# Start-up sequence of the encoder kernel: issue of the S5 parameter loads, the first gain row, and early PE activity

A Trainium2 kernel in Tile, reviewed for correctness before it was run.

## The reference

~~~python
import math
import jax, jax.numpy as jnp
from jax import lax
import numpy as np
D_MODEL = 1024
BATCH = 1
SEQ = 256
DEPTH = 2
M_MLSTM = 512
MLSTM_HEADS = 4
MLSTM_HEAD_DIM = M_MLSTM // MLSTM_HEADS
CHUNK = 128
CONV_WIDTH = 5
FORGET_BIAS_LO = 3.0
FORGET_BIAS_HI = 6.0
M_FOURIER = 256
FOURIER_GROUPS = 4
FOURIER_GROUP_DIM = M_FOURIER // FOURIER_GROUPS
M_S5 = 256
S5_GROUP = 16
S5_GROUPS = M_S5 // S5_GROUP
S5_STATE = 64
DT_MIN = 1e-3
DT_MAX = 1e-1
N_BRANCHES = 3
D_FF = 4 * D_MODEL
EPS = 1e-6
OFF_Q = 0
OFF_K = OFF_Q + M_MLSTM
OFF_V = OFF_K + M_MLSTM
OFF_O = OFF_V + M_MLSTM
OFF_IG = OFF_O + M_MLSTM
OFF_FG = OFF_IG + 2 * MLSTM_HEADS
OFF_FOURIER = OFF_FG + 2 * MLSTM_HEADS
OFF_S5 = OFF_FOURIER + M_FOURIER
OFF_GATE = OFF_S5 + M_S5
N_IN = OFF_GATE + N_BRANCHES * D_MODEL
kernel_name = 'hybrid_mlstm_fnet_s5_encoder'
F32 = jnp.float32
def rmsnorm(x, g):
    xf = x.astype(F32)
    y = xf * lax.rsqrt(jnp.mean(xf * xf, axis=-1, keepdims=True) + EPS)
    return y * g.astype(F32)
def centred_dwconv(x, w, b):
    xf = x.astype(F32)
    y = lax.conv_general_dilated(xf, w.astype(F32)[:, None, :], window_strides=(1,), padding='SAME',
                                 dimension_numbers=('NWC', 'WIO', 'NWC'), feature_group_count=xf.shape[-1])
    return y + b.astype(F32)
def mlstm_direction(q, k, v, ig, fg):
    bsz, s, nh, dh = q.shape
    nc = s // CHUNK
    def chunk(t):
        return t.reshape(bsz, nc, CHUNK, nh, -1).transpose(0, 3, 1, 2, 4)
    def chunk_g(t):
        return t.reshape(bsz, nc, CHUNK, nh).transpose(0, 3, 1, 2)
    q = chunk(q) * (dh ** -0.5)
    k = chunk(k)
    v = chunk(v)
    ig = chunk_g(ig)
    logf = jax.nn.log_sigmoid(chunk_g(fg))
    b = jnp.cumsum(logf, axis=-1)
    g = b[..., -1]
    a = g[..., None] - b + ig
    a_max = jnp.max(a, axis=-1)
    w = jnp.exp(a - a_max[..., None])
    c_loc = jnp.einsum('bhcl,bhcle,bhclk->bhcek', w, v, k)
    n_loc = jnp.einsum('bhcl,bhclk->bhck', w, k)
    def step(carry, inp):
        c_st, n_st, m_st = carry
        cl, nl, am, gc = inp
        m_new = jnp.maximum(gc + m_st, am)
        s_old = jnp.exp(gc + m_st - m_new)
        s_new = jnp.exp(am - m_new)
        c_new = s_old[..., None, None] * c_st + s_new[..., None, None] * cl
        n_new = s_old[..., None] * n_st + s_new[..., None] * nl
        return (c_new, n_new, m_new), (c_st, n_st, m_st)
    init = (jnp.zeros((bsz, nh, dh, dh), F32), jnp.zeros((bsz, nh, dh), F32), jnp.zeros((bsz, nh), F32))
    xs = (jnp.moveaxis(c_loc, 2, 0), jnp.moveaxis(n_loc, 2, 0), jnp.moveaxis(a_max, 2, 0), jnp.moveaxis(g, 2, 0))
    _, (c_prev, n_prev, m_prev) = lax.scan(step, init, xs)
    c_prev = jnp.moveaxis(c_prev, 0, 2)
    n_prev = jnp.moveaxis(n_prev, 0, 2)
    m_prev = jnp.moveaxis(m_prev, 0, 2)
    mask = jnp.tril(jnp.ones((CHUNK, CHUNK), dtype=bool))
    d_log = jnp.where(mask, b[..., :, None] - b[..., None, :] + ig[..., None, :], -jnp.inf)
    inter_log = b + m_prev[..., None]
    m_t = jnp.maximum(inter_log, jnp.max(d_log, axis=-1))
    scores = jnp.einsum('bhcld,bhcjd->bhclj', q, k) * jnp.exp(d_log - m_t[..., None])
    inter_w = jnp.exp(inter_log - m_t)
    num = jnp.einsum('bhclj,bhcjd->bhcld', scores, v) + inter_w[..., None] * jnp.einsum('bhcek,bhclk->bhcle', c_prev, q)
    den = jnp.sum(scores, axis=-1) + inter_w * jnp.einsum('bhclk,bhck->bhcl', q, n_prev)
    h = num / jnp.maximum(jnp.abs(den), jnp.exp(-m_t))[..., None]
    return h.transpose(0, 2, 3, 1, 4).reshape(bsz, s, nh, dh)
def mlstm_branch(z_qk, z_v, z_o, z_ig, z_fg, conv_w, conv_b, norm_g):
    bsz, s, _ = z_v.shape
    nh, dh = MLSTM_HEADS, MLSTM_HEAD_DIM
    qk = jax.nn.silu(centred_dwconv(z_qk, conv_w, conv_b))
    q = qk[..., :M_MLSTM].reshape(bsz, s, nh, dh)
    k = qk[..., M_MLSTM:].reshape(bsz, s, nh, dh)
    v = z_v.astype(F32).reshape(bsz, s, nh, dh)
    ig = z_ig.astype(F32)
    fg = z_fg.astype(F32)
    flip = lambda t: jnp.flip(t, axis=1)
    h_fwd = mlstm_direction(q, k, v, ig[..., :nh], fg[..., :nh])
    h_bwd = flip(mlstm_direction(flip(q), flip(k), flip(v), flip(ig[..., nh:]), flip(fg[..., nh:])))
    h = h_fwd + h_bwd
    mu = jnp.mean(h, axis=-1, keepdims=True)
    var = jnp.mean(jnp.square(h - mu), axis=-1, keepdims=True)
    h = ((h - mu) * lax.rsqrt(var + EPS)).reshape(bsz, s, M_MLSTM) * norm_g.astype(F32)
    return h * jax.nn.sigmoid(z_o.astype(F32))
def fourier_branch(z_f):
    bsz, s, _ = z_f.shape
    u = z_f.astype(F32).reshape(bsz, s, FOURIER_GROUPS, FOURIER_GROUP_DIM)
    y = jnp.real(jnp.fft.fft2(u, axes=(1, 3), norm='ortho'))
    return y.reshape(bsz, s, M_FOURIER)
def s5_direction(u, lam_re, lam_im, log_dt, b_re, b_im, c_re, c_im, reverse):
    lam_re = lam_re.astype(F32)
    lam_im = lam_im.astype(F32)
    dt = jnp.exp(log_dt.astype(F32))[:, None]
    mag = jnp.exp(lam_re * dt)
    lb_re = mag * jnp.cos(lam_im * dt)
    lb_im = mag * jnp.sin(lam_im * dt)
    den = lam_re * lam_re + lam_im * lam_im
    f_re = ((lb_re - 1.0) * lam_re + lb_im * lam_im) / den
    f_im = (lb_im * lam_re - (lb_re - 1.0) * lam_im) / den
    b_re = b_re.astype(F32)
    b_im = b_im.astype(F32)
    bb_re = f_re[..., None] * b_re - f_im[..., None] * b_im
    bb_im = f_re[..., None] * b_im + f_im[..., None] * b_re
    bu_re = jnp.einsum('gpc,bsgc->bsgp', bb_re, u)
    bu_im = jnp.einsum('gpc,bsgc->bsgp', bb_im, u)
    a_re = jnp.broadcast_to(lb_re, bu_re.shape)
    a_im = jnp.broadcast_to(lb_im, bu_im.shape)
    def combine(e1, e2):
        a1r, a1i, x1r, x1i = e1
        a2r, a2i, x2r, x2i = e2
        return (a1r * a2r - a1i * a2i, a1r * a2i + a1i * a2r,
                a2r * x1r - a2i * x1i + x2r, a2r * x1i + a2i * x1r + x2i)
    _, _, x_re, x_im = lax.associative_scan(combine, (a_re, a_im, bu_re, bu_im), axis=1, reverse=reverse)
    return jnp.einsum('gcp,bsgp->bsgc', c_re.astype(F32), x_re) - jnp.einsum('gcp,bsgp->bsgc', c_im.astype(F32), x_im)
def s5_branch(z_s, lam_re, lam_im, log_dt, b_re, b_im, c_re, c_im, d_skip, w_glu, b_glu):
    bsz, s, _ = z_s.shape
    u = z_s.astype(F32).reshape(bsz, s, S5_GROUPS, S5_GROUP)
    y = (d_skip.astype(F32) * u
         + s5_direction(u, lam_re[0], lam_im[0], log_dt[0], b_re[0], b_im[0], c_re[0], c_im[0], False)
         + s5_direction(u, lam_re[1], lam_im[1], log_dt[1], b_re[1], b_im[1], c_re[1], c_im[1], True))
    y = jax.nn.gelu(y).reshape(bsz, s, M_S5)
    zz = y @ w_glu.astype(F32) + b_glu.astype(F32)
    return zz[..., :D_MODEL] * jax.nn.sigmoid(zz[..., D_MODEL:])
def setup_inputs(seed: int = 0) -> dict:
    key = jax.random.key(seed)
    ks = jax.random.split(key, 32)
    def nrm(k, shape, scale):
        return jax.random.normal(k, shape, F32) * scale
    fg_bias = jnp.tile(jnp.linspace(FORGET_BIAS_LO, FORGET_BIAS_HI, MLSTM_HEADS, dtype=F32), 2)[None, :]
    b_in = jnp.concatenate([
        nrm(ks[6], (DEPTH, OFF_FG), 0.02),
        fg_bias + nrm(ks[7], (DEPTH, 2 * MLSTM_HEADS), 0.1),
        nrm(ks[8], (DEPTH, N_IN - OFF_FOURIER), 0.02)], axis=-1)
    lam_im0 = jnp.pi * jnp.arange(S5_STATE, dtype=F32)
    return {
        'x': jax.random.normal(ks[0], (BATCH, SEQ, D_MODEL), F32),
        'g_mix_pre': 1.0 + nrm(ks[1], (DEPTH, D_MODEL), 0.02),
        'g_mix_post': 1.0 + nrm(ks[2], (DEPTH, D_MODEL), 0.02),
        'g_ffn_pre': 1.0 + nrm(ks[3], (DEPTH, D_MODEL), 0.02),
        'g_ffn_post': 1.0 + nrm(ks[4], (DEPTH, D_MODEL), 0.02),
        'w_in': nrm(ks[5], (DEPTH, D_MODEL, N_IN), D_MODEL ** -0.5),
        'b_in': b_in,
        'conv_w': nrm(ks[9], (DEPTH, CONV_WIDTH, 2 * M_MLSTM), CONV_WIDTH ** -0.5),
        'conv_b': nrm(ks[10], (DEPTH, 2 * M_MLSTM), 0.02),
        'mlstm_norm_g': 1.0 + nrm(ks[11], (DEPTH, M_MLSTM), 0.02),
        'w_up_mlstm': nrm(ks[12], (DEPTH, M_MLSTM, D_MODEL), M_MLSTM ** -0.5),
        'w_up_fourier': nrm(ks[13], (DEPTH, M_FOURIER, D_MODEL), M_FOURIER ** -0.5),
        's5_lam_re': -0.5 + nrm(ks[14], (DEPTH, 2, S5_GROUPS, S5_STATE), 0.01),
        's5_lam_im': lam_im0 + nrm(ks[15], (DEPTH, 2, S5_GROUPS, S5_STATE), 0.01),
        's5_log_dt': jax.random.uniform(ks[16], (DEPTH, 2, S5_GROUPS), F32, math.log(DT_MIN), math.log(DT_MAX)),
        's5_b_re': nrm(ks[17], (DEPTH, 2, S5_GROUPS, S5_STATE, S5_GROUP), (2 * S5_GROUP) ** -0.5),
        's5_b_im': nrm(ks[18], (DEPTH, 2, S5_GROUPS, S5_STATE, S5_GROUP), (2 * S5_GROUP) ** -0.5),
        's5_c_re': nrm(ks[19], (DEPTH, 2, S5_GROUPS, S5_GROUP, S5_STATE), S5_STATE ** -0.5),
        's5_c_im': nrm(ks[20], (DEPTH, 2, S5_GROUPS, S5_GROUP, S5_STATE), S5_STATE ** -0.5),
        's5_d': nrm(ks[21], (DEPTH, S5_GROUPS, S5_GROUP), 1.0),
        'w_glu': nrm(ks[22], (DEPTH, M_S5, 2 * D_MODEL), M_S5 ** -0.5),
        'b_glu': nrm(ks[23], (DEPTH, 2 * D_MODEL), 0.02),
        'w_out': nrm(ks[24], (DEPTH, D_MODEL, D_MODEL), D_MODEL ** -0.5),
        'w_ffn1': nrm(ks[25], (DEPTH, D_MODEL, D_FF), D_MODEL ** -0.5),
        'w_ffn2': nrm(ks[26], (DEPTH, D_FF, D_MODEL), D_FF ** -0.5),
    }
def reference(x, g_mix_pre, g_mix_post, g_ffn_pre, g_ffn_post, w_in, b_in, conv_w, conv_b, mlstm_norm_g,
              w_up_mlstm, w_up_fourier, s5_lam_re, s5_lam_im, s5_log_dt, s5_b_re, s5_b_im, s5_c_re, s5_c_im,
              s5_d, w_glu, b_glu, w_out, w_ffn1, w_ffn2):
    bsz, s, _ = x.shape
    for l in range(DEPTH):
        h = rmsnorm(x, g_mix_pre[l])
        z = h @ w_in[l].astype(F32) + b_in[l].astype(F32)
        y_m = mlstm_branch(z[..., OFF_Q:OFF_V], z[..., OFF_V:OFF_O], z[..., OFF_O:OFF_IG],
                           z[..., OFF_IG:OFF_FG], z[..., OFF_FG:OFF_FOURIER],
                           conv_w[l], conv_b[l], mlstm_norm_g[l]) @ w_up_mlstm[l].astype(F32)
        y_f = fourier_branch(z[..., OFF_FOURIER:OFF_S5]) @ w_up_fourier[l].astype(F32)
        y_s = s5_branch(z[..., OFF_S5:OFF_GATE], s5_lam_re[l], s5_lam_im[l], s5_log_dt[l], s5_b_re[l], s5_b_im[l],
                        s5_c_re[l], s5_c_im[l], s5_d[l], w_glu[l], b_glu[l])
        gates = jax.nn.sigmoid(z[..., OFF_GATE:]).reshape(bsz, s, N_BRANCHES, D_MODEL)
        mixed = gates[..., 0, :] * y_m + gates[..., 1, :] * y_f + gates[..., 2, :] * y_s
        x = x + rmsnorm(mixed @ w_out[l].astype(F32), g_mix_post[l]).astype(x.dtype)
        h = rmsnorm(x, g_ffn_pre[l])
        f = jnp.square(jax.nn.relu(h @ w_ffn1[l].astype(F32))) @ w_ffn2[l].astype(F32)
        x = x + rmsnorm(f, g_ffn_post[l]).astype(x.dtype)
    return x
_drawn_inputs = setup_inputs
def setup_inputs(seed=0):
    import zlib
    import numpy as np
    out = dict(_drawn_inputs(seed))
    spreads = {}
    factors = {'g_mix_post': 2.877,
     'g_ffn_pre': 3.336,
     'g_ffn_post': 9.834,
     'conv_b': 5.992,
     'mlstm_norm_g': 5.03,
     's5_lam_re': 200.0,
     'b_glu': 4.798,
     's5_lam_im': 63.848,
     's5_log_dt': 64.0,
     's5_b_re': 64.0,
     's5_b_im': 64.0,
     's5_c_re': 64.0,
     's5_c_im': 64.0}
    for name, (base, spread) in spreads.items():
        noise = np.random.default_rng([zlib.crc32(name.encode()), seed]).standard_normal(out[name].shape)
        drawn = base * np.exp(spread * noise) if base else spread * noise
        out[name] = __import__('jax').numpy.asarray(drawn.astype(out[name].dtype))
    for name, factor in factors.items():
        out[name] = (out[name] * factor).astype(out[name].dtype)
    return out
~~~

## The kernel before

This version passed the check below.

Parts that the change does not touch are left out, as marked.

~~~python
import math
from contextlib import ExitStack
import numpy as np
import concourse.bass as bass
import concourse.tile as tile
from concourse import mybir
from concourse._compat import with_exitstack
F32 = mybir.dt.float32
F32R = mybir.dt.float32r
AF = mybir.ActivationFunctionType
ALU = mybir.AluOpType
P = 128
D = 1024
S = 256
NT = S // P
DEPTH = 2
NK = D // P
NH = 4
DH = 128
M_ML = NH * DH
M_FO = 256
FO_DIM = 64
M_S5 = 256
GC = 16
NG = M_S5 // GC
NST = 64
NGP = NG // 2
D_FF = 4 * D
EPS = 1e-6
OFF_Q = 0
OFF_V = 2 * M_ML
OFF_O = OFF_V + M_ML
OFF_IG = OFF_O + M_ML
OFF_FG = OFF_IG + 2 * NH
OFF_FO = OFF_FG + 2 * NH
OFF_S5 = OFF_FO + M_FO
OFF_GATE = OFF_S5 + M_S5
N_IN = OFF_GATE + 3 * D
NIGF = OFF_S5 - OFF_IG
LT = 4
JN = S // LT
HF = S // 2 + 1
CW = 5
TAIL = 4
MIX_TICK = (2.3, 2.5)
FFN_TICK = 1.0
FFN_SKIP = 6
MIX_SHARE = ((2.0, 1.0), (1.0, 2.0))
MEET = (("l0h0lh0l0Pl1hh1ll11ll", "hl0h0hlh0l0hPl1h1llll11l"), "hl0h0llP0101h11")
# ... lines 50 to 55 left out
MAGIC = 12582912.0
SIN_MAX = 3.1415925
SIN_TURN = 6.2831850
ROOT_D = math.sqrt(D)
GELU_C = math.sqrt(2.0 / math.pi)
C_ID, C_LE, C_GE, C_CD, C_SD, C_CS = 0, 128, 256, 384, 512, 640
C_JT = C_CS + NT * S
C_M2 = C_JT + JN
C_M8 = C_M2 + 4
C_HP = C_M8 + 2
C_E32 = C_HP + 1
NCST = C_E32 + 32
# ... lines 68 to 92 left out
ROWS = [("s5b", 2), ("qkb", 8), ("ob", 4), ("gb", 24), ("cw", 40), ("cb", 8), ("ng", 4),
        ("bg", 16), ("s5d", 2)]
ROFF = {}
# ... lines 96 to 99 left out
NROW = _o
@with_exitstack
def encoder_kernel(ctx: ExitStack, tc: tile.TileContext, a: dict, out: bass.AP):
    nc = tc.nc
    PSUM = bass.MemoryType.PSUM
    DRAM = bass.MemoryType.DRAM
    cp = ctx.enter_context(tc.tile_pool(name="cp", bufs=1))
    wp = ctx.enter_context(tc.tile_pool(name="wp", bufs=5))
    bp = ctx.enter_context(tc.tile_pool(name="bp", bufs=3))
    tp = ctx.enter_context(tc.tile_pool(name="tp", bufs=8))
    sp = ctx.enter_context(tc.tile_pool(name="sp", bufs=2))
    mmp = ctx.enter_context(tc.tile_pool(name="mmp", bufs=4, space=PSUM))
    accp = ctx.enter_context(tc.tile_pool(name="accp", bufs=2, space=PSUM))
    dp = ctx.enter_context(tc.tile_pool(name="dp", bufs=2, space=DRAM))
# ... lines 114 to 117 left out
    def mm_ps():
        return mmp.tile([P, 512], F32, tag="mm", name=nm("mm"))
    def acc_ps(which):
        return accp.tile([P, 512], F32, tag=f"acc{which}", name=nm("acc"))
    def ring(which, shape, dt=F32):
        return bp.tile(shape, dt, tag=f"ring{which}", name=nm(f"ring{which}"))
    def t1k(shape=None, dt=F32):
        return tp.tile(shape or [P, S], dt, tag="t1k", name=nm("t1k"))
    def junk():
        return t1k([P, 512], mybir.dt.bfloat16)
    def small(shape, tag, bufs=2):
        return sp.tile(shape, F32, tag=tag, name=nm(tag), bufs=bufs)
    def per(shape, name, dt=F32):
        return cp.tile(shape, dt, tag=name, name=name)
    act = nc.scalar.activation
    V = nc.vector
    G = nc.gpsimd
    stt = V.scalar_tensor_tensor
    mm = nc.tensor.matmul
    x_sb = per([P, NT, D], "x_sb")
    cst = per([P, NCST], "cst")
    mhalf = per([P, NT * NH], "mhalf")
    G.memset(mhalf, -0.5)
    ident = cst[:, C_ID:C_ID + P]
    ones_row = per([1, P], "ones_row")
    G.memset(ones_row, 1.0)
    hT = hhi, hlo = [per([P, NK, S], f"hT{i}", F32R) for i in range(2)]
    v_sb = per([P, NT, NH, DH + 1], "v_sb")
    G.memset(v_sb[:, :, :, DH:DH + 1], 1.0)
    QT = per([P, 2, 2 * NGP, P], "QT")
# ... lines 148 to 151 left out
    C_F, C_RHO, C_TURN, C_AF, C_A = 0, 2, 3, 4, 6
# ... lines 153 to 155 left out
    def wload(pieces, shape, in_ring=None):
        raw = wp.tile(shape, F32, tag="raw", name=nm("raw"))
        if in_ring:
            both = ring(in_ring, [P, 2] + shape[1:], F32R)
            hi, lo = both[:, 0], both[:, 1]
        else:
            hi = wp.tile(shape, F32R, tag="whi", name=nm("whi"), bufs=TAIL)
            lo = wp.tile(shape, F32R, tag="wlo", name=nm("wlo"), bufs=TAIL)
        for dst, src in pieces:
            nc.sync.dma_start(dst(raw), src)
        yield
        act(hi, raw, AF.Copy)
# ... lines 168 to 175 left out
    def now(gen):
        while True:
            try:
                next(gen)
            except StopIteration as e:
                return e.value
    class Feed:
        def __init__(self, specs):
            self.specs, self.gens, self.at = specs, [], [0, 0, 0]
        def load(self):
            if self.at[0] < len(self.specs):
                self.gens.append(wload(*self.specs[self.at[0]][1]))
                next(self.gens[-1])
                self.at[0] += 1
        def hi(self):
            if self.at[1] < len(self.specs):
                while self.at[0] < self.at[1] + 2 and self.at[0] < len(self.specs):
                    self.load()
                next(self.gens[self.at[1]])
                self.at[1] += 1
        def lo(self):
# ... lines 197 to 209 left out
    def mm3(o, lhi, llo, rhi, rlo, start, stop):
        mm(o, lhi, rhi, start=start, stop=False)
        mm(o, lhi, rlo, start=False, stop=False)
        mm(o, llo, rhi, start=False, stop=stop)
    def tokens(t, parts, together):
        tt = slice(t * P, (t + 1) * P)
        todo = []
        for then, n, units, kn in parts:
            ps = mm_ps()
            o = ps[:, :n]
            for k in range(NK):
                hi, lo = (w[:, k % kn, :] for w in units[k // kn])
                mm(o, hhi[:, k, tt], hi, start=k == 0, stop=False)
                mm(o, hlo[:, k, tt], hi, start=False, stop=False)
                if t > 0:
                    mm(o, hhi[:, k, tt], lo, start=False, stop=k == NK - 1)
            if t > 0:
                then(t, ps)
# ... lines 228 to 232 left out
    def last(t, todo):
        tt = slice(t * P, (t + 1) * P)
        while todo:
            then, ps, o, units, kn = todo.pop(0)
            for k in range(NK):
                mm(o, hhi[:, k, tt], units[k // kn][1][:, k % kn, :], start=False, stop=k == NK - 1)
            then(t, ps)
    side = [[], []]
    spent = [0.0, 0.0]
    share = [1.0, 1.0]
    def tick(budget):
        while budget > 0 and (side[0] or side[1]):
            i = 0 if not side[1] else 1 if not side[0] else int(spent[1] / share[1] < spent[0] / share[0])
            try:
                c = next(side[i][0])
                budget -= c
                if side[1 - i]:
# ... lines 250 to 259 left out
    def wstat_pair(w, c0, nk, ahi, alo, kper=4, budget=0.0):
        bank = mm_ps()
        ps = [bank[:, c * S:(c + 1) * S] for c in range(2)]
        for k0 in range(0, nk, kper):
# ... lines 264 to 270 left out
    def rstd_of(ss):
# ... lines 272 to 275 left out
        return s3
    def half(c):
        return slice(c * 512, (c + 1) * 512)
    def w2k():
        return sp.tile([P, 512], F32, tag="w2k", name=nm("w2k"), bufs=6)
    def prenorm(t, g):
        ss = small([P, 2], "ss", 4)
        for c in range(2):
            act(junk(), x_sb[:, t, half(c)], AF.Square, accum_out=ss[:, c:c + 1])
        rs = rstd_of(ss)
        yield
        hs = []
        for c in range(2):
            h = w2k()
            stt(h, x_sb[:, t, half(c)], rs, g[c], ALU.mult, ALU.mult)
            hs.append(h)
        yield
# ... lines 293 to 300 left out
    def norms(t, ps, gpost, gpre):
        ss = small([P, 2], "ss", 4)
        fg = []
        for c in range(2):
            act(junk(), ps[c], AF.Square, accum_out=ss[:, c:c + 1])
            f = w2k()
            stt(f, ps[c], ROOT_D, gpost[:, half(c)], ALU.mult, ALU.mult)
            fg.append(f)
        rs = rstd_of(ss)
        yield
        for c in range(2):
            xv = x_sb[:, t, half(c)]
            stt(xv, fg[c], rs, xv, ALU.mult, ALU.add)
            if gpre is None:
                nc.sync.dma_start(out[0, t * P:(t + 1) * P, half(c)], xv)
        if gpre is not None:
            for _ in prenorm(t, gpre):
# ... lines 318 to 320 left out
    def meet(products, chain0, chain1, feed, order):
        def stage(chain):
            next(chain, None)
        products(0)
        with ordered():
# ... lines 326 to 335 left out
    def load_gains(gpre, gpost, between=lambda: None):
        gg = ring("A", [P, 2, D])
        if gpost is not None:
            nc.sync.dma_start(gg[:, 1, :], gpost.partition_broadcast(P))
        between()
        if gpre is not None:
            nc.sync.dma_start(gg[:, 0, :], gpre.partition_broadcast(P))
        return gg
    def exp_cols(o, xin, shape, tag, scratch=None):
# ... lines 345 to 355 left out
        V.tensor_scalar(k, k, 127.0, 8388608.0, ALU.add, ALU.mult)
        V.tensor_copy(ki, k)
        stt(o, p, 1.0, ki.bitcast(F32), ALU.add, ALU.mult)
    def log1p_cols(o, e, shape, tag):
        s, q, p = (small(shape, f"{tag}{i}", 1) for i in range(3))
        V.tensor_scalar(s, e, 2.0, None, ALU.add)
        V.reciprocal(s, s)
        V.tensor_mul(s, s, e)
        V.tensor_mul(q, s, s)
        V.tensor_scalar(p, q, 1.0 / 15, 1.0 / 13, ALU.mult, ALU.add)
        V.tensor_mul(p, p, q)
        for n in (11, 9, 7, 5, 3):
            stt(p, p, 1.0 / n, q, ALU.add, ALU.mult)
        V.tensor_scalar(p, p, 2.0, 2.0, ALU.mult, ALU.add)
        V.tensor_mul(o, p, s)
    pc, pch = [], []
    cols_gen = {}
    def load_columns(l):
        rows = w2k()[:, 0:P]
        def put(name, src):
            o = ROFF[name]
            n = dict(ROWS)[name]
            nc.sync.dma_start(rows[o:o + n, :], src)
        b = a["b_in"]
        put("s5b", b[l, OFF_S5:OFF_GATE].rearrange("(r c) -> r c", c=P))
        put("qkb", b[l, OFF_Q:OFF_V].rearrange("(r c) -> r c", c=P))
        put("ob", b[l, OFF_O:OFF_IG].rearrange("(r c) -> r c", c=P))
        put("gb", b[l, OFF_GATE:N_IN].rearrange("(r c) -> r c", c=P))
        put("cw", a["conv_w"][l].rearrange("w (r c) -> (w r) c", c=P))
        put("cb", a["conv_b"][l].rearrange("(r c) -> r c", c=P))
        put("ng", a["mlstm_norm_g"][l].rearrange("(r c) -> r c", c=P))
        put("bg", a["b_glu"][l].rearrange("(r c) -> r c", c=P))
        put("s5d", a["s5_d"][l].rearrange("(r g) c -> r (g c)", r=2))
        yield 0.5
        ps = mm_ps()
        transpose(ps[:, :NROW], rows[:NROW, :], NROW)
        c = per([P, NROW], f"pc{l}")
        V.tensor_copy(c, ps[:, :NROW])
        ch = per([P, NROW], f"pch{l}")
        V.tensor_scalar(ch, c, 0.5, None, ALU.mult)
        pc.append(c)
        pch.append(ch)
        yield 0.3
    def col(l, name, i=0, n=1, half=False):
        t = pch[l] if half else pc[l]
        return t[:, ROFF[name] + i:ROFF[name] + i + n]
    def s5_columns():
        R = 2 * 2 * NGP
        rows = Wt[0:R, 0, 0:3].rearrange("p g t c -> p g (t c)")
        ld = Wt[0:R, 1, 0, 0, 0:2]
        nc.sync.dma_start(ld, a["s5_log_dt"].rearrange("l d (gp g) -> (l d gp) g", g=2))
        nc.sync.dma_start(rows[:, 0], a["s5_lam_re"].rearrange("l d (gp g) p -> (l d gp) (g p)", g=2))
        nc.sync.dma_start(rows[:, 1], a["s5_lam_im"].rearrange("l d (gp g) p -> (l d gp) (g p)", g=2))
        yield 0.0
        V.tensor_copy(rows[:, 2].rearrange("r (g p) -> r g p", g=2), ld.unsqueeze(2).broadcast_to([R, 2, NST]))
        ps = acc_ps(1)
        for i in range(3):
            transpose(ps[:, i * R:(i + 1) * R], rows[:, i], R)
        used = [0]
        def ct():
            i = used[0]
            used[0] += 1
            return QT[:, 0, i // 4, (i % 4) * R:(i % 4 + 1) * R]
        lre, lim, ld, dt = ct(), ct(), ct(), ct()
        V.tensor_copy(QT[:, 0, 0, 0:3 * R], ps[:, 0:3 * R])
        exp_cols(dt, ld, [P, R], None, [ct() for _ in range(4)])
        X, th, tn, om, E, kk, r, s1, sh, cm1, mag, lm1, den, d2, n1, n2 = (ct() for _ in range(16))
        V.tensor_tensor(th, lim, dt, ALU.mult)
        V.tensor_tensor(X, lre, dt, ALU.mult)
        V.tensor_scalar(kk, th, INV_2PI, MAGIC, ALU.mult, ALU.add)
        V.tensor_scalar(kk, kk, MAGIC, None, ALU.subtract)
        stt(r, kk, -TWO_PI_1, th, ALU.mult, ALU.add)
        stt(r, kk, -TWO_PI_2, r, ALU.mult, ALU.add)
        stt(r, kk, -TWO_PI_3, r, ALU.mult, ALU.add)
        V.tensor_scalar(r, r, SIN_MAX, -SIN_MAX, ALU.min, ALU.max)
        act(s1, r, AF.Sin)
        act(sh, r, AF.Sin, scale=0.5)
        act(tn, X, AF.Tanh, scale=0.5)
        V.tensor_scalar(om, tn, -1.0, 1.0, ALU.mult, ALU.add)
        V.reciprocal(om, om)
        stt(E, tn, 2.0, om, ALU.mult, ALU.mult)
        V.tensor_scalar(mag, E, 1.0, None, ALU.add)
        stt(cm1, sh, -2.0, sh, ALU.mult, ALU.mult)
        stt(lm1, cm1, 1.0, E, ALU.add, ALU.mult)
        V.tensor_add(lm1, lm1, cm1)
        c = lambda i: par[:, i, :]
        V.tensor_scalar(c(C_A), lm1, 1.0, None, ALU.add)
        V.tensor_mul(c(C_A + LT - 1), mag, s1)
        V.tensor_mul(c(C_RHO), mag, mag)
        V.tensor_mul(c(C_RHO), c(C_RHO), c(C_RHO))
        V.tensor_scalar(c(C_TURN), r, INV_2PI, None, ALU.mult)
        V.tensor_mul(den, lre, lre)
        V.tensor_mul(d2, lim, lim)
        V.tensor_add(den, den, d2)
        V.reciprocal(den, den)
        V.tensor_mul(n1, lm1, lre)
        V.tensor_mul(n2, c(C_A + LT - 1), lim)
        V.tensor_add(n1, n1, n2)
        V.tensor_mul(c(C_F), n1, den)
        V.tensor_mul(n1, c(C_A + LT - 1), lre)
        V.tensor_mul(n2, lm1, lim)
        V.tensor_sub(n1, n1, n2)
        V.tensor_mul(c(C_F + 1), n1, den)
# ... lines 459 to 469 left out
    def s5_tables(l):
        W16 = 2 * NGP
        tb_ps = (lambda: acc_ps(1)) if l == 0 else mm_ps
        def bd(t, b):
            return t.rearrange("p (d g) -> p d g", d=2)[:, :, 4 * b:4 * b + 4]
        for b in range(2):
            X = ring("A", [P, 2, LT, 2, 8 * GC])
            T = ring("B" if l == 0 and b == 0 else "A", [P, 2048])
            Qb = ring("A", [P, 2, 8, LT, 2 * GC])
            braw = T[:, 0:256].rearrange("p (r n) -> p r n", r=2)
            crow = T[:, 256:768].rearrange("p (r d u n) -> p r d u n", r=2, d=2, u=2)
# ... lines 481 to 483 left out
            for i, n in enumerate(("s5_b_re", "s5_b_im")):
                for d in range(2):
                    nc.sync.dma_start(braw[:, i, d * 64:(d + 1) * 64].rearrange("p (g c) -> p g c", c=GC),
                                      a[n][l, d, 8 * b:8 * b + 8].rearrange("(gp g) p c -> (g p) gp c", g=2))
            for i, n in enumerate(("s5_c_re", "s5_c_im")):
                src = a[n][l, :, 8 * b:8 * b + 8].rearrange("d g c p -> (g c) d p")
                for dup in range(2):
                    nc.sync.dma_start(crow[:, i, :, dup, :], src)
            yield 0.0
            fcol = par.rearrange("p i (l w) -> p i l w", l=2)[:, :, l]
# ... lines 494 to 520 left out
            NE = LT - 1
# ... lines 522 to 567 left out
            for d in range(2):
                for part in range(2):
                    for r in range(2):
                        for q in range(4):
                            rows = slice(32 * q, 32 * q + 32)
                            kw = dict(start=r == 0, stop=r == 1, skip_group_check=True)
                            wq = Wt[:, r, d * NGP + 4 * b + q]
                            if part == 0:
                                o = 96 if d == 0 else 224
                                mm(kp[rows, o:o + 32], Bb[:, r, d * 4 + q], wq[:, 0 if d == 0 else LT - 1], **kw)
                            else:
                                o = P if d == 0 else 0
                                mm(kp[rows, o:o + 96], Qb[:, r, d * 4 + q, LT - 1 if d == 0 else 0],
                                   wq[:, d:d + 3].rearrange("p t c -> p (t c)"), **kw)
            ks = w2k()
            for _ in cols_gen.get(l, ()):
                pass
# ... lines 585 to 588 left out
            kd = dp.tile([P, 224], F32, tag="kd", name=nm("kd"))
            nc.sync.dma_start(kd, ks[:, 0:224])
            for tau in range(LT):
                o = 96 - 32 * tau
                nc.sync.dma_start(Tt[32 * tau:32 * tau + 32, 4 * b:4 * b + 4, :],
                                  kd.rearrange("(q c) n -> c q n", q=4)[:, :, o:o + P])
            yield 0.6
# ... lines 596 to 606 left out
    def s5_inputs(zsT):
        zd = dp.tile([NGP, 32, LT, JN], F32, tag="zd", name=nm("zd"))
        nc.sync.dma_start(by_channel(zd), zsT.rearrange("p k t j -> p k (t j)"))
        U = cp.tile([P, NGP, JN], F32, tag="zb2", name=nm("U"))
        for tau in range(LT):
            nc.sync.dma_start(U[32 * tau:32 * tau + 32], by_chunk(zd, tau))
        return U
    def by_channel(d):
# ... lines 615 to 617 left out
    def s5_branch(l, U, yg):
        Z = ring("A", [P, 2, NGP, 2, JN])
        for d in range(2):
            plus, minus = (ALU.add, ALU.subtract) if d == 0 else (ALU.subtract, ALU.add)
            for b in range(2):
                g0 = d * NGP + 4 * b
                bps = acc_ps(1)
                for g in range(4):
                    for r in range(2):
                        mm(bps[:, (g * 2 + r) * JN:(g * 2 + r + 1) * JN], QT[:, r, g0 + g, :], U[:, 4 * b + g, :],
                           start=True, stop=True, skip_group_check=True)
                v4 = lambda t: t.rearrange("p (g r j) -> p g r j", g=4, r=2)
                cb = tabC[:, g0:g0 + 4].unsqueeze(2).broadcast_to([P, 4, 2, JN])
                sb = tabS[:, g0:g0 + 4].unsqueeze(2).broadcast_to([P, 4, 2, JN])
                zg = Z[:, d, 4 * b:4 * b + 4]
                t1, t2 = v4(w2k()), v4(w2k())
                V.tensor_tensor(t1, v4(bps), cb, ALU.mult)
                V.tensor_tensor(t2, v4(bps), sb, ALU.mult)
# ... lines 636 to 646 left out
                yield 1.8
                t1, t2 = v4(w2k()), v4(w2k())
                V.tensor_tensor(t1, zg, cb, ALU.mult)
                V.tensor_tensor(t2, zg, sb, ALU.mult)
# ... lines 651 to 655 left out
        for g in range(NGP):
            o = g * JN
            mm(yp[:, o:o + JN], Tt[:, g, :], U[:, g, :], start=True, stop=False, skip_group_check=True)
            for d in range(2):
                for r in range(2):
                    w = Wt[:, r, d * NGP + g].rearrange("p t c -> p (t c)")
                    if d == 0:
                        mm(yp[:, o + 1:o + JN], w, Z[:, d, g, r, 0:JN - 1], start=False, stop=False,
                           skip_group_check=True)
                    else:
                        mm(yp[:, o:o + JN - 1], w, Z[:, d, g, r, 1:JN], start=False, stop=r == 1,
                           skip_group_check=True)
        yield 0.0
        q = w2k()
        act(q, yp, AF.Square)
        V.tensor_scalar(q, q, 0.044715, 1.0, ALU.mult, ALU.add)
        V.tensor_tensor(q, yp, q, ALU.mult)
        act(q, q, AF.Tanh, scale=GELU_C)
        g_ = w2k()
        stt(g_, q, 1.0, yp, ALU.add, ALU.mult)
        yield 1.6
        gd = dp.tile([NGP, 32, LT, JN], F32, tag="gd", name=nm("gd"))
        for t in range(LT):
            nc.sync.dma_start(by_chunk(gd, t), g_[32 * t:32 * t + 32].rearrange("c (g j) -> c g j", g=NGP))
        gp = w2k()
        nc.sync.dma_start(gp.rearrange("p (k n) -> p k n", k=2), by_channel(gd))
        yield 0.0
        for ct in range(2):
            src = gp[:, ct * S:(ct + 1) * S].rearrange("p (t j) -> p t j", t=LT)
            tok = lambda t: t.rearrange("p (j t) -> p t j", t=LT)
            act(tok(yg[0][:, ct]), src, AF.Copy, scale=0.5)
            stt(tok(yg[1][:, ct]), src, 0.5, tok(yg[0][:, ct]).bitcast(F32), ALU.mult, ALU.subtract)
        yield 0.8
    def stabilisers(l, zf, st):
# ... lines 690 to 708 left out
        ge = cst[:, C_GE:C_GE + P]
        kw = dict(skip_group_check=True)
        mm(cps[:, 0:4], le, nl[:, 0, 0:4], start=True, stop=True, **kw)
        mm(cps[:, 4:8], ones, nl[:, 1, 4:8], start=True, stop=False, **kw)
        mm(cps[:, 4:8], ge, nl[:, 0, 4:8], start=False, stop=True, **kw)
        mm(cps[:, 8:12], ones, nl[:, 0, 0:4], start=True, stop=False, **kw)
        mm(cps[:, 8:12], le, nl[:, 1, 0:4], start=False, stop=True, **kw)
        mm(cps[:, 12:16], ge, nl[:, 1, 4:8], start=True, stop=True, **kw)
        cum = small([P, NT, 8], "cum", 1)
        V.tensor_copy(cum, cps[:, 0:16].rearrange("p (t c) -> p t c", t=NT))
# ... lines 719 to 733 left out
        md = dp.tile([8, S], F32, tag="md", name=nm("md"))
        nc.sync.dma_start(md, M8)
        Gm = st["Gm"]
        nc.sync.dma_start(Gm.rearrange("p r s -> p (r s)"),
                          md.rearrange("r s -> (r s)").partition_broadcast(P))
        cps2 = acc_ps(0)
# ... lines 740 to 744 left out
        Gx = [sp.tile([P, NH, P], F32, tag="gx", name=nm("gx"), bufs=2) for _ in range(2)]
# ... lines 746 to 754 left out
    def fourier(zf, fo_y):
        for c in range(2):
            ps = acc_ps(0)
            for k in range(NT):
                mm(ps[:, :S], zf[:, k, 4 * NH + c * P:4 * NH + (c + 1) * P],
                   cst[:, C_CS + k * S:C_CS + (k + 1) * S], start=k == 0, stop=k == NT - 1)
            pq = t1k()
            act(pq, ps[:, :S], AF.Copy)
            ps2 = acc_ps(0)
            mm(ps2[:, 0:HF], cst[:, C_CD:C_CD + P], pq[:, 0:HF], start=True, stop=True, skip_group_check=True)
            mm(ps2[:, S:S + HF - 2], cst[:, C_SD:C_SD + P], pq[:, HF:S], start=True, stop=True, skip_group_check=True)
            ev = t1k()
            act(ev[:, 0:HF], ps2[:, 0:HF], AF.Copy)
# ... lines 768 to 788 left out
    def cells(l, qk, st, h):
        r8, em, Gm, Gx = (st[k] for k in ("r8", "em", "Gm", "Gx"))
        if "hm" not in st:
            st["hm"] = [cp.tile([P, NH, DH], F32, tag=f"zb{t}", name=nm("hm")) for t in range(NT)]
# ... lines 793 to 796 left out
        for jt in range(NT):
            mm(sps[jt], qk[:, NH + h, jt * P:(jt + 1) * P], qk[:, h, :], start=True, stop=True,
               skip_group_check=True)
        pt = {}
        for d in range(2):
# ... lines 802 to 809 left out
        for t in range(NT):
            nps = acc_ps(0)
            for d in range(2):
                js = [j for j in range(NT) if (j <= t if d == 0 else j >= t)]
                for i, j in enumerate(js):
                    mm(nps[:, d * 256:d * 256 + DH + 1], pt[d, j][:, t * P:(t + 1) * P], v_sb[:, j, h, :],
                       start=i == 0, stop=i == len(js) - 1, skip_group_check=True)
            nv = nps.rearrange("p (d c) -> p d c", d=2)
            rd = small([P, 2], "rd", 4)
# ... lines 819 to 840 left out
    def cell_out(l, ym, st):
        hm = st["hm"]
        for h in range(NH):
# ... lines 844 to 847 left out
            stt(y, oth[:, h, :], 1.0, ps[:, :S], ALU.add, ALU.mult)
            g = col(l, "ng", h, half=True)
            act(ym[:, 0, h, :], y, AF.Copy, scale=g)
            stt(ym[:, 1, h, :], y, g, ym[:, 0, h, :].bitcast(F32), ALU.mult, ALU.subtract)
# ... lines 852 to 860 left out
    def mixer(l, iu, vu, after):
        w = a["w_in"][l]
        B = MIX_TICK[l]
        share[:] = MIX_SHARE[l]
        spent[:] = 0.0, 0.0
        wm, wf, wg = a["w_up_mlstm"][l], a["w_up_fourier"][l], a["w_glu"][l]
        bc_igf = w2k()[:, 0:NIGF]
        nc.sync.dma_start(bc_igf, a["b_in"][l, OFF_IG:OFF_S5].partition_broadcast(P))
        zf = cp.tile([P, NT, NIGF], F32, tag="zb1", name=nm("zf"))
        zsT = cp.tile([P, 2, LT, JN], F32, tag="zb0", name=nm("zsT"))
        bc_v = w2k()
        nc.sync.dma_start(bc_v, a["b_in"][l, OFF_V:OFF_O].partition_broadcast(P))
        if l == 0:
            nc.sync.dma_start(cst[:, P:NCST], a["cst"][:, P:NCST])
            next(cols_gen.setdefault(0, load_columns(0)))
            next(tables)
        def igf(t, ps):
            V.tensor_add(zf[:, t, :], ps[:, :NIGF], bc_igf)
# ... lines 879 to 891 left out
        for c in range(2):
            act(zsT[:, c].rearrange("p e j -> p j e"), ps[:, c * S:(c + 1) * S].rearrange("p (j e) -> p j e", e=LT),
                AF.Identity, bias=col(l, "s5b", c))
        qk = ring("B", [P, 8, S])
        st = {"Gm": ring("B", [P, 8, S])}
        fo_y = ring("B", [P, 2, 2, S], F32R)
        U = s5_inputs(zsT)
        if l > 0:
# ... lines 900 to 911 left out
        for c2 in range(2):
            ps = wstat_pair(w, OFF_O + c2 * 2 * P, NK, hhi, hlo, budget=B)
            for c in range(2):
                i = c2 * 2 + c
                act(oth[:, i, :], ps[:, c * S:(c + 1) * S], AF.Tanh, scale=0.5, bias=col(l, "ob", i, half=True))
        def gate_pair(g, c2, dst, budget):
            ps = wstat_pair(w, OFF_GATE + g * D + c2 * 2 * P, NK, hhi, hlo, budget=budget)
            for c in range(2):
                i = c2 * 2 + c
                act(dst(i), ps[:, c * S:(c + 1) * S], AF.Tanh, scale=0.5, bias=col(l, "gb", g * 8 + i, half=True))
        if l == 0:
            flush(1)
        th1, th2 = (ring("A", [P, NK, S]) for _ in range(2))
        if l == 0:
            side[1].append(s5_branch(l, U, yg))
# ... lines 927 to 930 left out
        flush(0)
        ym = ring("B", [P, 2, NH, S], F32R)
        side[0].append(cell_out(l, ym, st))
        def pair_products(o, w, c0, nk, hi, lo):
# ... lines 935 to 941 left out
        def fourier_up():
            for h in range(2):
                fu = wcols(wf, 0, 2, h * 4 * P, 4 * P)
                for j in range(2):
                    ps = mm_ps()
                    pair_products(ps, fu, j * 2 * P, 2, fo_y[:, 0], fo_y[:, 1])
                    g = pair(th1, h * 2 + j)
# ... lines 949 to 954 left out
        def glu_up():
            for n2 in range(4):
                c0 = n2 * 2 * P
                gu = wunit([(lambda r: r[:, :, 0:2 * P], wg[:, c0:c0 + 2 * P].rearrange("(k p) c -> p k c", p=P)),
                            (lambda r: r[:, :, 2 * P:4 * P],
                             wg[:, D + c0:D + c0 + 2 * P].rearrange("(k p) c -> p k c", p=P))], [P, 2, 4 * P])
                gate, value = mm_ps(), mm_ps()
                pair_products(gate, gu, 2 * P, 2, yg[0], yg[1])
                pair_products(value, gu, 0, 2, yg[0], yg[1])
                s2, z1 = w2k(), w2k()
                for c in range(2):
                    cs = slice(c * S, (c + 1) * S)
                    act(s2[:, cs], gate[:, cs], AF.Tanh, scale=0.5, bias=col(l, "bg", 8 + n2 * 2 + c, half=True))
                for c in range(2):
                    cs = slice(c * S, (c + 1) * S)
# ... lines 970 to 974 left out
        def own_gate(n2):
            th0 = w2k()
            gate_pair(0, n2, lambda i: th0[:, (i - n2 * 2) * S:(i - n2 * 2 + 1) * S], B)
            return th0
        def mlstm_up(mix, gates):
            for n2 in range(4):
# ... lines 981 to 983 left out
                mu = wcols(wm, 0, 4, n2 * 2 * P, 2 * P)
                ps = mm_ps()
                pair_products(ps, mu, 0, NH, ym[:, 0], ym[:, 1])
                stt(th0, th0, 1.0, ps, ALU.add, ALU.mult)
# ... lines 988 to 993 left out
        flush()
        mix = [ring("B", [P, NK, S], F32R) for _ in range(2)]
        mlstm_up(mix, gates)
        wo = {}
# ... lines 998 to 1003 left out
        def outproj(k, t, cs=range(2)):
            hi, lo = wo[k]
            for c in cs:
                mm3(aps[t][c], mix[0][:, k, t * P:(t + 1) * P], mix[1][:, k, t * P:(t + 1) * P],
                    hi[:, 0, half(c)], lo[:, 0, half(c)], k == 0, k == NK - 1)
        def products(t):
            if t == 0:
# ... lines 1011 to 1014 left out
            else:
                for k in range(1, TAIL + 1):
                    outproj(k, 1)
                for c in range(2):
                    for k in range(TAIL + 1, NK):
                        outproj(k, 1, [c])
        gpre = [gg[:, 0, half(c)] for c in range(2)]
        meet(products, norms(0, aps[0], gg[:, 1], gpre), norms(1, aps[1], gg[:, 1], gpre), after, MEET[0][l])
    GROUPS = ((512, None), (256, "A"))
# ... lines 1024 to 1032 left out
    def ffn(l, groups, after):
        w1, w2 = a["w_ffn1"][l], a["w_ffn2"][l]
        last = l + 1 == DEPTH
        NF = D_FF // P
# ... lines 1037 to 1040 left out
        def hidden(f0, n):
            nt = n // P
            hd = ring("B", [P, 2, nt, S], F32R)
            for i in range(nt):
                hid[f0 // P + i] = (hd, i)
            def then(t, ps):
                r = w2k()
                act(r[:, :n], ps[:, :n], AF.Relu)
                V.tensor_tensor(r[:, :n], r[:, :n], r[:, :n], ALU.mult)
                pt = mm_ps()
                for i in range(nt):
                    transpose(pt[:, i * P:(i + 1) * P], r[:, i * P:(i + 1) * P])
# ... lines 1053 to 1055 left out
        for t in range(NT):
            tokens(t, parts, True)
        aps = [[acc_ps(t) for _ in range(2)] for t in range(NT)]
        def f1(c):
            ps = wstat_pair(w1, c * 2 * P, NK, hhi, hlo, budget=FFN_TICK if c >= FFN_SKIP else 0.0)
            hd = ring("B", [P, 2, 2, S], F32R)
            r, q = w2k(), w2k()
            act(r, ps, AF.Relu)
            V.tensor_tensor(q, r, r, ALU.mult)
            split(hd, slice(0, 2), q.rearrange("p (i s) -> p i s", i=2), slice(0, S))
            for i in range(2):
                hid[c * 2 + i] = (hd, i)
        def f2(kk, tlist, ns=range(2), final=NF - 1):
            if kk not in wf2:
                wf2[kk] = wcols(w2, kk, 1, 0, D)
            hi, lo = wf2[kk]
            hd, i = hid[kk]
            for t in tlist:
                tt = slice(t * P, (t + 1) * P)
                for n in ns:
                    mm3(aps[t][n], hd[:, 0, i, tt], hd[:, 1, i, tt], hi[:, 0, half(n)], lo[:, 0, half(n)],
                        kk == 0, kk == final)
        first = sum(g[1] for g in groups) // P // 2
        tail = TAIL + 2
        todo = 0
        for c in range(first, NF // 2):
            f1(c)
            while todo < 2 * c - 1 and todo < NF - tail:
                f2(todo, range(NT))
                todo += 1
                if todo % 2 == 0 and todo >= 4 and c < NF // 2 - 1:
                    break
        while todo < NF - tail:
            f2(todo, range(NT))
            todo += 1
        flush()
        lead = range(NF - tail, NF - TAIL)
        rest = range(NF - TAIL, NF)
        for kk in lead:
            wf2[kk] = wcols(w2, kk, 1, 0, D, in_ring="A")
        gg = load_gains(None if last else a["g_mix_pre"][l + 1], a["g_ffn_post"][l], after.load)
        gpre = None if last else [gg[:, 0, half(c)] for c in range(2)]
        def products(t):
            if t == 0:
                for kk in (*lead, *rest):
                    f2(kk, [0])
            else:
                for kk in rest:
                    f2(kk, [1], final=lead[-1])
                for n in range(2):
                    for kk in lead:
                        f2(kk, [1], [n], lead[-1])
        meet(products, norms(0, aps[0], gg[:, 1], gpre), norms(1, aps[1], gg[:, 1], gpre), after, MEET[1])
    nc.sync.dma_start(x_sb[:, 0, half(0)], a["x"][0, 0:P, half(0)])
    nc.scalar.dma_start(x_sb[:, 0, half(1)], a["x"][0, 0:P, half(1)])
    g_row = [w2k()[0:1] for _ in range(2)]
    for c in range(2):
        nc.scalar.dma_start(g_row[c], a["g_mix_pre"][0:1, half(c)])
    nc.sync.dma_start(cst[:, 0:P], a["cst"][:, 0:P])
    iu, vu, groups = [], [], []
    feed = mixer_units(0, iu, vu)
    for _ in range(2):
        feed.load()
    nc.sync.dma_start(x_sb[:, 1, :], a["x"][0, P:2 * P, :])
    feed.load()
    g_mix = []
    for c in range(2):
        g_mix.append(mm_ps())
        mm(g_mix[c], ones_row, g_row[c], start=True, stop=True)
    for t in range(NT):
        for _ in prenorm(t, g_mix):
            pass
    feed.all()
    scols = s5_columns()
    next(scols)
    tables = s5_tables(0)
    for _ in scols:
        pass
    side[1].append(tables)
    for l in range(DEPTH):
        mixer(l, iu, vu, ffn_units(l, groups))
        if l + 1 < DEPTH:
            side[0].append(load_columns(l + 1))
            side[0].append(s5_tables(l + 1))
        iu, vu = [], []
        ffn(l, groups, mixer_units(l + 1, iu, vu) if l + 1 < DEPTH else Feed([]))
        groups = []
_INS = ['x', 'g_mix_pre', 'g_mix_post', 'g_ffn_pre', 'g_ffn_post', 'w_in', 'b_in', 'conv_w', 'conv_b',
        'mlstm_norm_g', 'w_up_mlstm', 'w_up_fourier', 's5_lam_re', 's5_lam_im', 's5_log_dt', 's5_b_re', 's5_b_im',
        's5_c_re', 's5_c_im', 's5_d', 'w_glu', 'b_glu', 'w_out', 'w_ffn1', 'w_ffn2']
def kernel(**inputs):
    import concourse.bacc as _bacc
    from concourse.bass_utils import run_bass_kernel_spmd as _run
    nc = _bacc.Bacc("TRN2", target_bir_lowering=False, num_devices=1,
                     dynamic_dma_scratch_size=1024)
    arrays, aps = {}, {}
    host = {n: np.ascontiguousarray(inputs[n]) for n in _INS}
    host["cst"] = shape_constants()
    for n, v in host.items():
        arrays[f"in_{n}_dram"] = v
        aps[n] = nc.dram_tensor(f"in_{n}_dram", v.shape, mybir.dt.from_np(v.dtype), kind="ExternalInput").ap()
    out = nc.dram_tensor("out_0_dram", (1, S, D), F32, kind="ExternalOutput").ap()
    with tile.TileContext(nc, schedule_with_timeline_sim=True) as tc:
        encoder_kernel(tc, aps, out)
    r = _run(nc, [arrays], core_ids=[0])
    return r.results[0]["out_0_dram"]
~~~

## The change

The edit shortens the start of the kernel. The S5 parameter loads go out early on the ACT queue, so that the SP queue serves the constants and the first weights sooner. The first pre-norm gain comes in as one row in a ring buffer instead of two separate half rows. While the first loads are in flight, ten zero-valued bf16 matmuls into a scratch PSUM bank keep the tensor engine busy, so that its clock gate is open when real work arrives.

~~~diff
--- before.py
+++ after.py
@@ -402,11 +402,11 @@
     def s5_columns():
         R = 2 * 2 * NGP
         rows = Wt[0:R, 0, 0:3].rearrange("p g t c -> p g (t c)")
         ld = Wt[0:R, 1, 0, 0, 0:2]
-        nc.sync.dma_start(ld, a["s5_log_dt"].rearrange("l d (gp g) -> (l d gp) g", g=2))
-        nc.sync.dma_start(rows[:, 0], a["s5_lam_re"].rearrange("l d (gp g) p -> (l d gp) (g p)", g=2))
-        nc.sync.dma_start(rows[:, 1], a["s5_lam_im"].rearrange("l d (gp g) p -> (l d gp) (g p)", g=2))
+        nc.scalar.dma_start(ld, a["s5_log_dt"].rearrange("l d (gp g) -> (l d gp) g", g=2))
+        nc.scalar.dma_start(rows[:, 0], a["s5_lam_re"].rearrange("l d (gp g) p -> (l d gp) (g p)", g=2))
+        nc.scalar.dma_start(rows[:, 1], a["s5_lam_im"].rearrange("l d (gp g) p -> (l d gp) (g p)", g=2))
         yield 0.0
         V.tensor_copy(rows[:, 2].rearrange("r (g p) -> r g p", g=2), ld.unsqueeze(2).broadcast_to([R, 2, NST]))
         ps = acc_ps(1)
         for i in range(3):
@@ -1107,11 +1107,17 @@
                         f2(kk, [1], [n], lead[-1])
         meet(products, norms(0, aps[0], gg[:, 1], gpre), norms(1, aps[1], gg[:, 1], gpre), after, MEET[1])
     nc.sync.dma_start(x_sb[:, 0, half(0)], a["x"][0, 0:P, half(0)])
     nc.scalar.dma_start(x_sb[:, 0, half(1)], a["x"][0, 0:P, half(1)])
-    g_row = [w2k()[0:1] for _ in range(2)]
-    for c in range(2):
-        nc.scalar.dma_start(g_row[c], a["g_mix_pre"][0:1, half(c)])
+    g_row = ring("A", [1, D])
+    nc.scalar.dma_start(g_row, a["g_mix_pre"][0:1, :])
+    scols = s5_columns()
+    next(scols)
+    idle = junk()
+    G.memset(idle, 0.0)
+    ips = mm_ps()
+    for _ in range(10):
+        mm(ips, idle[:, 0:P], idle, start=True, stop=True)
     nc.sync.dma_start(cst[:, 0:P], a["cst"][:, 0:P])
     iu, vu, groups = [], [], []
     feed = mixer_units(0, iu, vu)
     for _ in range(2):
@@ -1120,15 +1126,13 @@
     feed.load()
     g_mix = []
     for c in range(2):
         g_mix.append(mm_ps())
-        mm(g_mix[c], ones_row, g_row[c], start=True, stop=True)
+        mm(g_mix[c], ones_row, g_row[:, half(c)], start=True, stop=True)
     for t in range(NT):
         for _ in prenorm(t, g_mix):
             pass
     feed.all()
-    scols = s5_columns()
-    next(scols)
     tables = s5_tables(0)
     for _ in scols:
         pass
     side[1].append(tables)
~~~

## The check

The check is the build for the chip, then a run in the instruction-level simulator with its race detector on. The run must end, and the outputs must be finite and agree with the reference within bounds. The ways it can end:

A. it passes
B. a data race: two accesses to the same memory (SBUF, PSUM or DRAM) that nothing orders, a PSUM bank conflict among them
C. a semaphore race: a wait that different increments can meet, or an increment or clear that is not ordered with a wait and can change what the wait sees
D. deadlock or hang: instructions wait on each other for ever, whether the build finds the cycle, the simulator stops, or the run times out
E. NaN or inf turns up in an output or on the way
F. wrong values: finite, but they differ from the reference by more than the check allows
G. a read of memory that was never written or still holds another tile's data, or an access out of bounds
H. the build refuses the kernel: no space, an operand or instruction that the hardware rules do not allow, or a check of the builder such as low-precision accumulation
I. the chip stops the program with an error

## The review, before the run

**PSUM bank of the idle matmuls.** `ips = mm_ps()` takes one of the four `mm` banks. Ten matmuls write it with `start=True, stop=True`, so each group closes before the next opens. All ten are on one engine and cover the same 512 columns.

Nothing reads `ips`. Its release therefore depends only on those matmuls, which wait only for `G.memset(idle, 0.0)`. In tag order come `ips`, `g_mix[0]`, `g_mix[1]`, then the token banks. The fifth tile may need the bank of `ips`, which is free early, so no cycle arises. The pools still fill exactly 8 banks: 4 `mm`, 2 `acc0` and 2 `acc1`.

**Operands of the idle matmuls.** `junk()` is `[P, 512]` bf16, 1024 bytes per partition, the same as a `[P, S]` fp32 `t1k` tile, so the slot does not grow. The memset covers the whole tile, so no NaN is read. Both operands are bf16, the output is fp32, N is 512 and M is 128. This is one bank, as the Trainium skill's page "PSUM — Partial Sum Buffer" requires. The zeros never reach another tile. A tile written and never read is already normal here, since the Square activations write to `junk()`.

**Gain row.** `ring("A", [1, D])` is 4 KiB on one partition. Ring A slots already hold 8 KiB tiles, such as `[P, 2, D]`, so SBUF use does not rise. The load writes all 1024 elements. `g_row[:, half(c)]` is `[1, 512]`, which matches `ones_row` `[1, P]` with K=1, and the products are the same as before.

Ring A has three slots. `g_row` is the first tile written there, and both its readers are the `g_mix` matmuls. Those need only that load, `ones_row` and free `mm` banks. Later ring A tiles (such as `X` and `Qb` of `s5_tables(0)`, then `Z`, `th1` and `gg`) may wait for this slot, but it is released before the mixer starts. Dropping two `w2k` tiles only loosens that tag.

A one-partition tile in a tag whose other visible users have 128 partitions is unusual. Slots take the maximum size of the tag and are padded to 128 partitions, so the tile should start at partition 0.

**S5 columns moved earlier.** The first stage of `s5_columns` issues only three loads into `Wt`: 32 rows at `[0:R, 0, 0:2]` and two words per row at `[0:R, 1, 0, 0, 0:2]`. These regions do not overlap. It needs neither `ident` nor any computed value.

The transposes come after `yield 0.0`, in `for _ in scols`, which still follows the `cst[:, 0:P]` load. The code now between the two stages is the memset and the idle matmuls, the loads of `cst[:, 0:P]` and `x_sb[:, 1, :]`, weight feeding, `g_mix` and `prenorm`. The shown parts use `wp`, `w2k`, `t1k`, `mm` and `hT`, among others, not `Wt`, `QT` or `par`. `s5_tables(0)` is still only created there, and its body first runs at `next(tables)` in `mixer`, after the columns are finished.

**Queue change.** The three loads have the same access patterns on `nc.scalar` as on `nc.sync`. Both are hardware descriptor queues, per the Trainium skill's page "DMA: Bandwidth & Descriptors". Their targets have no earlier user in the shown code, so ACT should not stall on a slot. The kernel already mixes both queues, and the readers' completion waits are generated. There are no hand-written semaphores in the changed lines.

**Names and lifetimes.** `idle`, `ips`, `g_row` and `scols` replace nothing used later in the shown code. `g_row` and `g_mix` were already live for the whole function, so releases do not depend on Python references being dropped.

**Numerics.** No arithmetic that reaches the output changes.

**Least trust.** First, the repeated `mm(ips, idle[:, 0:P], idle, start=True, stop=True)` without `skip_group_check`; closed groups over one identical range should satisfy the check. Second, the one-partition tile in `ringA`. A tightly tuned schedule could also shift under the timeline scheduler, but every new tile frees early.

Chances: A 90%, B 1%, C 1%, D 3%, E 0.5%, F 1%, G 1%, H 2%, I 0.5%.

Forecast: A.

## The result

The version passed the check. It also gave the right result on a Trainium2 chip.

## Which parts matter

Each of these was run through the same check:

- the change without its part at lines 406 to 408 (from `nc.sync.dma_start(ld, a["s5_log_dt"].rearrange("l d (gp g) -> (l d gp)`) of the kernel before: passed the check
- the change without its part at lines 1124 to 1124 (from `mm(g_mix[c], ones_row, g_row[c], start=True, stop=True)`) of the kernel before: was refused by the build ("AssertionError: matmul contraction dimension (K) mismatch: lhsT has 1, rhs has 1024 /   line 1163, in kernel: encoder_kernel(tc, aps, out) /   line 1130, in encoder_kernel: mm(g_mix[c], ones_row, g_row[c], start=True, stop=True)")

## Why

The version passed, and the two part-runs agree with the reading. The accesses that moved are still ordered, and no value that reaches the output changed.

**Gain row.** `g_row = ring("A", [1, D])` is filled by one DMA over all 1024 elements. Its only readers are the two `mm(g_mix[c], ones_row, g_row[:, half(c)], start=True, stop=True)`, which wait for that load. `half(c)` gives `c * 512` to `(c + 1) * 512`, so each operand is `[1, 512]` and K is 1 on both sides.

The slip here was tried. With the old `g_row[c]` on the new tile, the build refuses with "matmul contraction dimension (K) mismatch: lhsT has 1, rhs has 1024". The old name was a list of two rows; the new one is a tile, so `[c]` indexes its partition dimension. The two edits must go together.

**Ring A slots.** There are three slots (`bufs=3`), and `g_row` is the first visible tile of the tag. In the visible code the next users are `X` and `Qb` of `s5_tables(0)` for `b == 0`, since `T` goes to ring B there. For `b == 1` both `X` and `T` are in ring A; whichever of them is written first is then the fourth tile and may wait for `g_row`'s slot.

In code order the holder's readers, the `g_mix` matmuls, come before that waiter. They need only the row's load, `ones_row` and free `mm` banks, so no cycle forms. Whether left-out lines put other tiles in ring A earlier is not visible.

**Bank of the idle matmuls.** `ips` takes one of four `mm` banks. All ten matmuls run on one engine, cover the same columns, and open and close their group each time, so no group is open when the next begins. The bank is released by these matmuls alone, which wait only for `G.memset(idle, 0.0)`. The next holder comes later in the code and waits for that release. Nothing in the visible code reads the zeros in `ips`.

Leaving out the memset would make the matmuls read an unwritten tile (not run). Leaving `ips` open with `stop=False` would leave a group open in a bank that is handed on (not run).

**S5 columns.** The first stage of `s5_columns`, up to `yield 0.0`, only issues three loads into separate parts of `Wt`: two at index 0 of its second dimension, at third indices 0 and 1, and one at index 1 of its second dimension. The copy and the transposes follow the yield. They still run in `for _ in scols`, after `nc.sync.dma_start(cst[:, 0:P], ...)` in code order.

Only `scols = s5_columns()` and `next(scols)` moved. Had the loop that drains the generator moved up as well, the transposes would have been traced before the load of the constants, whose first 128 columns are `ident` (not run). `s5_tables(0)` still starts its body after the columns are done.

**Queue.** The loads now issue from `nc.scalar`. With them back on `nc.sync`, in the new early place, the check also passes. The queue therefore does not carry correctness; the generated completion waits do.

**Not settled.** No run removes the idle matmuls, restores the old place of `next(scols)` or gives the cycle counts of the two versions. That these parts are harmless follows from the full version passing; that they save time is not shown. Much of the tag use lies in lines left out.

## On a chip

The version also gave the right result on a Trainium2 chip, so correctness there is settled for that run, while speed is not. The Trainium skill's page "TensorE: Matmul & The Clock Gate" gives a cold gap of N ÷ 1.2 GHz, so ten matmuls of N=512 would last about 4.3 µs if all ran at the cold rate, against a free-running window of about 3.4 µs. Whether the clock gate opens and stays open until the first real matmul is not shown by anything here.

## The review in hindsight

The forecast was right. The deciding steps were three. The review noted that the moved stage "issues only three loads into `Wt`" and that the transposes still follow the load of `cst[:, 0:P]`. It counted the shape of `g_row[:, half(c)]` as `[1, 512]` with K=1, which is exactly the place where the run without that part was refused. It also showed that `ips` and `idle` depend on nothing but one memset.

One step is worded loosely: "it is released before the mixer starts". Tile may move ready work, so no such moment is guaranteed. What rules out a cycle is that the readers of `g_row` come earlier in code order than the tile that may wait for its slot, and need nothing from it.

The two places named as least trusted, the repeated closed groups without `skip_group_check` and the one-partition tile in `ringA`, were accepted by the check. The review had given an argument for each, but worded both with "should".

## What to carry to other kernels

When a list of tiles becomes one tile, check every index on the old name: here `g_row[c]` still parses but selects a partition, and the build refused it for the K mismatch. When a generator's first stage is moved up, list what that stage touches and what the stages after the yield still need before them. Moving a load to another issuing queue did not decide the result here: the check passed with the S5 loads on either queue.
